# A change to a kernel

A Trainium2 kernel in raw Bass. Each change is traced through the code before it is run; then its result is given, and at the end why.

## The inputs

From the reference program:

~~~python
D_MODEL = 1024
BATCH = 1
SEQ = 512
DEPTH = 1
N_META = 16
N_HEADS = 16
N_KV_HEADS = 4
HEAD_DIM = 64
Q_GROUP = N_HEADS // N_KV_HEADS
WINDOW = 128
BLOCK = 128
SSM_WIDTH = D_MODEL // 2
SSM_GROUP_CH = 16
SSM_GROUPS = SSM_WIDTH // SSM_GROUP_CH
SSM_STATE = 64
N_DIR = 2
DT_MIN = 1e-3
DT_MAX = 1e-1
D_FF = 2816
EPS = 1e-6
NEG = -1e30
ATTN_Q = N_HEADS * HEAD_DIM
ATTN_KV = N_KV_HEADS * HEAD_DIM
SPLITS = [ATTN_Q, ATTN_Q + ATTN_KV, ATTN_Q + 2 * ATTN_KV,
          ATTN_Q + 2 * ATTN_KV + SSM_WIDTH,
          ATTN_Q + 2 * ATTN_KV + SSM_WIDTH + D_MODEL]
IN_COLS = ATTN_Q + 2 * ATTN_KV + SSM_WIDTH + 2 * D_MODEL
kernel_name = "hybrid_s5_swa_macaron_encoder"
~~~

The reference program's inputs, by name, type and shape:

~~~text
x: float32 [1, 512, 1024]
meta_tokens: float32 [16, 1024]
ffn1_norm: float32 [1, 1024]
ffn1_w_gate: float32 [1, 1024, 2816]
ffn1_w_up: float32 [1, 1024, 2816]
ffn1_w_down: float32 [1, 2816, 1024]
mix_norm: float32 [1, 1024]
w_in: float32 [1, 1024, 4096]
ssm_lam_re: float32 [1, 2, 32, 64]
ssm_lam_im: float32 [1, 2, 32, 64]
ssm_log_dt: float32 [1, 2, 32]
ssm_b_re: float32 [1, 2, 32, 64, 16]
ssm_b_im: float32 [1, 2, 32, 64, 16]
ssm_c_re: float32 [1, 2, 32, 16, 64]
ssm_c_im: float32 [1, 2, 32, 16, 64]
ssm_d: float32 [1, 512]
ssm_w_glu: float32 [1, 512, 512]
attn_sink: float32 [1, 16]
w_branch_ssm: float32 [1, 512, 1024]
w_branch_attn: float32 [1, 1024, 1024]
w_out: float32 [1, 1024, 1024]
ffn2_norm: float32 [1, 1024]
ffn2_w_gate: float32 [1, 1024, 2816]
ffn2_w_up: float32 [1, 1024, 2816]
ffn2_w_down: float32 [1, 2816, 1024]
final_norm: float32 [1024]
~~~

## The kernel

This version passes the check below. Parts that the changes do not touch are left out, as marked.

~~~python
import math
from contextlib import ExitStack
import numpy as np
import concourse.bass as bass
from concourse import mybir
F32 = mybir.dt.float32
F32R = mybir.dt.float32r
ALU = mybir.AluOpType
ACT = mybir.ActivationFunctionType
AX = mybir.AxisListType
P = 128
D = 1024
KD = D // P
SEQ, META = 512, 16
T = META + SEQ
# ... lines 16 to 23 left out
GROUPS, STATE, CH = 32, 64, 16
SSM = GROUPS * CH
KS = SSM // P
GB = P // CH
CHUNK = 8
NCH = T // CHUNK
MCH = META // CHUNK
OCH = NCH - MCH
# ... lines 32 to 34 left out
COL_GA = COL_GS + D
# ... lines 36 to 74 left out
class Chain:
    def __init__(self, eng, sem):
        self.eng, self.sem, self.base, self.n = eng, sem, 0, 0
    def __call__(self, ins):
        self.n += 1
        ins.then_inc(self.sem, 1)
        self.eng.wait_ge(self.sem, self.base + self.n)
    def loop(self, i, steps, first=0):
        self.start, self.n = self.n, self.n - first * steps
        self.base, self.steps, self.first = i * steps, steps, first
    def end_loop(self, times):
        done = self.n - self.start + self.first * self.steps
        assert done == self.steps, (done, self.steps)
        self.base, self.n = 0, self.start + times * self.steps
def build(nc, x, meta_tokens, ffn1_norm, ffn1_w_gate, ffn1_w_up, ffn1_w_down, mix_norm, w_in,
# ... lines 90 to 93 left out
    with ExitStack() as ctx:
        def sb(name, shape, dt=F32, stack=ctx):
            return stack.enter_context(nc.sbuf_tensor(name, shape, dt))
        def sem(name):
            return ctx.enter_context(nc.semaphore(name))
# ... lines 99 to 104 left out
        y_nat = final_area[:, KD * T:KD * T + 4 * D].rearrange("p (t n) -> p t n", t=4)
# ... lines 106 to 121 left out
        PS = ctx.enter_context(nc.psum_tensor("PS", [P, 8, 512], F32))
# ... lines 123 to 130 left out
        Y = diag_row[:, 0:SEQ].rearrange("p (g k) -> p g k", g=GB)
        y1, arg = ssum[:, 0:SEQ], sq[:, 0:SEQ]
        dist_made, dist = diag_row[:, 0:DIST], shared[:, 0:DIST]
        power_tmp = [diag_row[:, (3 + q) * P:(4 + q) * P] for q in (0, 1)]
        with ExitStack() as s0:
            x_nat = sb("x_nat", [P, 4, D], stack=s0)
            m_nat = sb("m_nat", [META, D], stack=s0)
        ffn_mem = []
        for n in (1, 2):
            with ExitStack() as s1:
                ffn_mem.append(dict(
                    gh=sb(f"g_hi{n}", [P, KF, T if n == 1 else SEQ], F32R, s1),
                    gl=sb(f"g_lo{n}", [P, KF, T if n == 1 else SEQ], F32R, s1), t1=gate_buf, t2=up_buf))
# ... lines 144 to 168 stand in the diff
            yah = sb("yah", [P, KD, SEQ], F32R, s2)
            yal = sb("yal", [P, KD, SEQ], F32R, s2)
            with ExitStack() as s3:
                sc = sb("sc", [P, 2, QG, META + 3 * WINDOW], stack=s3)
                mx = sb("mx", [P, 2, QG], stack=s3)
                negm = sb("negm", [P, 2, QG], stack=s3)
                sk = sb("sk", [P, 2, QG], stack=s3)
                den = sb("den", [P, 2, QG], stack=s3)
                rs = sb("rs", [P, 2, QG], stack=s3)
                pt = sb("pt", [P, 2, 3, QG, P], stack=s3)
                ptm = sb("ptm", [META, 2, QG, P], stack=s3)
            ysh = sb("ysh", [P, KS, SEQ], F32R, s2)
            ysl = sb("ysl", [P, KS, SEQ], F32R, s2)
            with ExitStack() as s3:
                zh = sb("zh", [P, KS, SEQ], F32R, s3)
                zl = sb("zl", [P, KS, SEQ], F32R, s3)
                sig = sb("sig", [P, 2, SEQ], stack=s3)
                ysf = sb("ysf", [P, 2, SEQ], stack=s3)
            with ExitStack() as s3:
                mgh = sb("mgh", [P, KD, SEQ], F32R, s3)
                mgl = sb("mgl", [P, KD, SEQ], F32R, s3)
        u_dram = nc.dram_tensor("u_regroup", [KS, GB, CH, CHUNK, NCH], F32, kind="Internal").ap()
        y_dram = nc.dram_tensor("y_regroup", [KS, CHUNK, CH, GB, OCH], F32, kind="Internal").ap()
        dist_dram = nc.dram_tensor("dist", [P, DIST], F32, kind="Internal").ap()
        x_loaded, const_loaded, consts_made = sem("x_loaded"), sem("const_loaded"), sem("consts_made")
        w_loaded = [sem("w_loaded0"), sem("w_loaded1")]
        w_hi, w_lo, chunk_done = sem("w_hi"), sem("w_lo"), sem("chunk_done")
        chain_sem, pool_chain = sem("dve_chain"), sem("pool_chain")
        x_tr = sem("x_transposed")
        meta_in = sem("meta_in")
        dist_iota, dist_abs, dist_ready = sem("dist_iota"), sem("dist_abs"), sem("dist_ready")
        dist_out, dist_in = sem("dist_out"), sem("dist_in")
        late_loaded = sem("late_loaded")
        sp_paced = sem("sp_paced")
        norms = [{k: sem(f"{k}_{n}") for k in ("h_ready", "sq_ready", "xh_ready", "sum_ready", "xl_ready",
                                               "ssq_mm", "var_ready", "rcol_ready", "diag_ready",
                                               "bcast_mm", "rstd_ready")} for n in range(4)]
        ups = [{k: sem(f"{k}_{n}") for k in ("gate_mm", "gate_scaled", "silu_done", "up_scaled",
                                             "gg_ready", "gh_ready", "gl_ready")} for n in (1, 2)]
        out_mm = sem("out_mm")
        u_mm, u_ready = sem("u_mm"), sem("u_ready")
# ... lines 210 to 216 stand in the diff
            "toep_in", "u_in", "sin_mm", "sin_ev", "sx_ready", "y_mm", "y_ev", "y_in", "gelu_arg",
            "gelu_exp", "z_ready"))
        (proj_mm, proj_ev, s_mm, sc_done, negm_ready, exp_done, p_ready, t_mm, pt_act, pt_dve, pv_mm,
         yah_ready, yal_ready) = (sem(n) for n in (
            "proj_mm", "proj_ev", "s_mm", "sc_done", "negm_ready", "exp_done", "p_ready", "t_mm", "pt_act",
            "pt_dve", "pv_mm", "yah_ready", "yal_ready"))
        zh_ready, zl_ready, glu_mm, glu_sig, ysf_ready, ysh_ready, ysl_ready = (sem(n) for n in (
            "zh_ready", "zl_ready", "glu_mm", "glu_sig", "ysf_ready", "ysh_ready", "ysl_ready"))
        gates_mm, branch_mm, gates_scaled, gates_sig, mg_ready, mgh_ready, mgl_ready = (sem(n) for n in (
            "gates_mm", "branch_mm", "gates_scaled", "gates_sig", "mg_ready", "mgh_ready", "mgl_ready"))
        hg_ready, fin_mm, fin_act, fin_dve, stored = (sem(n) for n in (
            "hg_ready", "fin_mm", "fin_act", "fin_dve", "stored"))
        block = ctx.enter_context(nc.Block())
        def halves(base_bank, wide):
            if wide:
                return [(PS[:, base_bank + a, 0:HALF], slice(a * HALF, (a + 1) * HALF)) for a in (0, 1)]
            return [(PS[:, base_bank, 0:SEQ], slice(META, T))]
# ... lines 234 to 248 left out
        def _(sp):
            def weight_chunk(c, parts, settle=False):
                sp.wait_ge(w_lo, c.plus(OPEN - 1))
                if settle:
                    sp.sem_inc(sp_paced, 1)
                for n, (dst, src) in enumerate(parts):
                    inc = 16 if n + 1 < len(parts) else LOAD - 16 * n
                    sp.dma_start(dst, src).then_inc(w_loaded[c.slot], inc)
# ... lines 257 to 259 left out
                nk = w.shape[0] // P
                return wraw[:, c.slot, t0:t0 + nk, :], kview(w)[:, :, ds(col, P)]
            def ffn_stream(c_up, c_down, wg, wu, wd):
                with sp.Fori(0, KF // 2) as i:
                    for j in (0, 1):
                        c, col = At(c_up + j, i, 2), i * (2 * P) + j * P
                        weight_chunk(c, [tiles_of(c, 0, wg, col), tiles_of(c, KD, wu, col)])
                with sp.Fori(0, KD // 2) as i:
                    for j in range(4):
                        c = At(c_down + j, i, 4)
                        k0 = (j % 2) * (KF // 2)
                        src = kview(wd)[:, k0:k0 + KF // 2, ds(i * (2 * P) + (j // 2) * P, P)]
# ... lines 272 to 278 stand in the diff
            win = w_in[0]
            for j in range(KS // 2):
                c, col = At(C_U + j), COL_U + 2 * j * P
                weight_chunk(c, [tiles_of(c, 0, win, col), tiles_of(c, KD, win, col + P)])
            def att_chunk(a, j):
                c = At(C_ATT + 4 * a + j)
                if j < 2:
                    weight_chunk(c, [tiles_of(c, 0, win, (COL_K, COL_V)[j] + a * P)])
                else:
                    weight_chunk(c, [
                        (wraw[:, c.slot, t * KD:(t + 1) * KD, b * DH:(b + 1) * DH],
                         kview(win)[:, :, ds((2 * QG * a + b * QG + 2 * (j - 2) + t) * DH, DH)])
                        for t in (0, 1) for b in (0, 1)])
            def state_params(i):
                for ri, c_par in enumerate((ssm_c_re, ssm_c_im)):
                    for dr in (0, 1):
                        sp.dma_start(c_raw[:, ri, dr * STATE:(dr + 1) * STATE],
                                     c_par[0, dr].rearrange("g c p -> (g c) p")[ds(i * P, P), :]
                                     ).then_inc(ssm_in, 16)
                for ri, b_par in enumerate((ssm_b_re, ssm_b_im)):
                    for dr in (0, 1):
                        sp.dma_start(b_raw[dr * STATE:(dr + 1) * STATE, ri],
                                     b_par[0, dr].rearrange("g p c -> p g c")[:, ds(i * GB, GB), :]
                                     ).then_inc(ssm_in, 16)
            sp.wait_ge(chunk_done, C_U + OPEN)
# ... lines 304 to 306 left out
            sp.wait_ge(u_ready, KS)
            sp.dma_start(u_dram.rearrange("b g c s k -> (g c) b (s k)"),
                         uT[:].rearrange("p b s k -> p b (s k)")).then_inc(u_out, 16)
            def load_u(i):
                for s in range(CHUNK):
                    sp.dma_start(U[s * CH:(s + 1) * CH, :, :],
                                 u_dram[ds(i, 1)].rearrange("o g c s k -> s c (o g) k")[s]).then_inc(u_in, 16)
            def ssm_batch(i, more):
                if more:
                    sp.wait_ge(kernels_ready, i + 1)
                    sp.sem_inc(sp_paced, 1)
                    state_params(i + 1)
                sp.wait_ge(krow_ev, i * 5 + 5)
                for s in range(CHUNK):
                    c0 = (CHUNK - 1 - s) * CH
                    sp.dma_start(toep[s * CH:(s + 1) * CH, :, :], krow[:, :, c0:c0 + P]).then_inc(toep_in, 16)
                if not more:
                    sp.wait_ge(kernels_ready, KS)
                    sp.wait_ge(dist_out, 16)
                    sp.dma_start(dist, dist_dram).then_inc(dist_in, 16)
                sp.wait_ge(y_ev, i + 1)
                sp.sem_inc(sp_paced, 1)
                sp.dma_start(y_dram[ds(i, 1)].rearrange("o t c g k -> (o t c) (g k)"),
                             Y.rearrange("p g k -> p (g k)")).then_inc(y_out, 16)
                if more:
                    load_u(i + 1)
                sp.wait_ge(y_out, i * 16 + 16)
                sp.sem_inc(sp_paced, 1)
                for g in range(GB):
                    sp.dma_start(yT[g * CH:(g + 1) * CH, :].rearrange("c (t k) -> c t k", t=CHUNK),
                                 y_dram[ds(i, 1)].rearrange("o t c g k -> g c (o t) k")[g]).then_inc(y_in, 16)
            sp.wait_ge(u_out, 16)
# ... lines 339 to 342 left out
            with sp.Fori(0, KS - 1) as i:
# ... lines 344 to 350 left out
            with sp.Fori(0, KD // 2) as i:
                col_end = sp.snap(i * (2 * P) + 2 * P)
# ... lines 353 to 361 left out
            with sp.Fori(0, KD // 4) as i:
# ... lines 363 to 366 left out
            for t in range(4):
                sp.wait_ge(fin_act, t + 1)
                sp.wait_ge(fin_dve, t + 1)
                sp.dma_start(out[0, t * P:(t + 1) * P, :], y_nat[:, t, :]).then_inc(stored, 16)
            sp.wait_ge(stored, 64)
# ... lines 372 to 485 left out
        def _(pe):
            def passes(bank, wide, c, t0, nk, hi, lo, k0, first, last, wait_k=None):
                outs = halves(bank, wide)
                for k in range(nk):
# ... lines 490 to 492 left out
                    for n, (w, xt) in enumerate(todo):
                        for ps, tok in outs:
                            if xt.shape[-1] == SEQ:
                                tok = slice(0, SEQ)
                            ins = pe.matmul(ps, w[:, c.slot, t0 + k, :], xt[:, k0 + k, tok],
                                            start=first and k == 0 and n == 0,
# ... lines 499 to 551 left out
                        pe.wait_ge(norms[2 * n + 1]["h_ready"], At(m, i, 2).plus(OPEN - 1))
                        for h in (0, 1):
                            c = At(c_down + 2 * m + h, i, 4)
                            chunk_ready(c)
                            pe.wait_ge(s["gl_ready"], KF if h else KF // 2)
                            passes(4 * m, wide, c, 0, KF // 2, g["gh"], g["gl"], h * (KF // 2),
                                   h == 0, h == 1).then_inc(chunk_done, 1)
            pe.sem_inc(chunk_done, OPEN)
            pe.sem_inc(pv_mm, OPEN)
            pe.wait_ge(consts_made, 4)
            pe.wait_ge(x_loaded, 32)
            for k in range(KD):
                ins = pe.transpose(PS[:, 0, k * META:(k + 1) * META], m_nat[:, k * P:(k + 1) * P],
# ... lines 565 to 570 stand in the diff
                    ins = pe.transpose(PS[:, (k + 1) % 8, t * P:(t + 1) * P],
                                       x_nat[:, t, k * P:(k + 1) * P], ident[:])
                ins.then_inc(x_tr, 1)
            pe.wait_ge(norms[0]["h_ready"], KD + OPEN)
            ffn(0, C_UP1, C_DOWN1, True)
            F, B = slice(0, STATE), slice(STATE, P)
            def c_transposes(i, bank, col):
                pe.wait_ge(ssm_in, i * 128 + 128)
                for ri in (0, 1):
                    ins = pe.transpose(PS[:, bank, col + ri * P:col + (ri + 1) * P], c_raw[:, ri, :], ident[:])
                ins.then_inc(ct_mm, 1)
            def w1_transposes(i):
                pe.wait_ge(w1t_ready, i + 1)
                for ri in (0, 1):
                    for g in range(GB):
                        ins = pe.transpose(PS[:, 2 * ri + g // 4, (g % 4) * P:(g % 4 + 1) * P],
# ... lines 587 to 595 stand in the diff
                ins.then_inc(sin_mm, 1)
                pe.wait_ge(kernels_ready, i + 1)
                pe.wait_ge(sin_ev, i * 8 + 8)
                for g in range(GB):
# ... lines 600 to 605 stand in the diff
                        for q, ri in ((0, 0), (2, 1)):
                            ins = pe.matmul(o, bb[part, q, g, :],
# ... lines 608 to 623 stand in the diff
                    pe.wait_ge(krow_ev, i * 5 + 5)
                    w1_transposes(i + 1)
            def project(a):
                c = At(C_ATT + 4 * a)
                chunk_ready(c)
                passes(4, True, c, 0, KD, xh, xl, 0, True, True).then_inc(chunk_done, 1)
                c = At(C_ATT + 4 * a + 1)
                chunk_ready(c)
                for t in range(5):
                    t0 = 0 if t == 0 else META + (t - 1) * P
                    o = PS[:, 6 + t // 4, (t % 4) * P:(t % 4 + 1) * P]
                    for k in range(KD):
# ... lines 636 to 639 left out
                if a == 0:
                    w1_transposes(0)
                    pe.wait_ge(w1_ev, 2)
# ... lines 643 to 652 left out
            for j in range(KS // 2):
                c = At(C_U + j)
                chunk_ready(c)
                for t in (0, 1):
# ... lines 657 to 660 left out
                    if bt == 0:
                        sum_squares(1)
                        c_transposes(0, 5, 0)
# ... lines 664 to 673 left out
            def groups_of(a):
                def scores(gi, heads):
                    n, b = groups[gi]
                    part = slice(b * DH, (b + 1) * DH)
# ... lines 678 to 699 left out
                def values(gi):
                    n, b = groups[gi]
                    kb = max(n - 1, 0)
                    pe.wait_ge(pt_act, a * 16 + (2 * gi + 3))
                    pe.wait_ge(pt_dve, a * 24 + (3 * gi + 4))
                    if b == 0:
                        pe.wait_ge(yah_ready, a * 4 + (n - 1 + OPEN))
                        pe.wait_ge(yal_ready, a * 4 + (n - 1 + OPEN))
                    o = PS[b * DH:(b + 1) * DH, 0 if n % 2 else 3, :]
                    for j in range(blocks(n)):
                        pe.matmul(o, vt[:, 1 + kb + j, b * DH:(b + 1) * DH],
                                  pt[:, gi % 2, j].rearrange("p r q -> p (r q)"), start=j == 0, stop=False)
                    pe.matmul(o, vt[0:META, 0, b * DH:(b + 1) * DH],
                              ptm[:, gi % 2].rearrange("p r q -> p (r q)"), start=False, stop=True
# ... lines 714 to 719 stand in the diff
                        values(gi - 1)
                    if gi < last_group:
# ... lines 722 to 728 stand in the diff
            groups_of(1)
            c = At(C_GLU)
            chunk_ready(c)
            pe.wait_ge(yah_ready, 8 + OPEN)
            pe.wait_ge(yal_ready, 8 + OPEN)
            for m in range(KS):
                ins = passes(m, False, c, m * KS, KS, zh, zl, 0, True, True, zl_ready if m == 0 else None)
            ins.then_inc(chunk_done, 1)
            pe.wait_ge(ysh_ready, KS)
            with pe.Fori(0, KD // 2) as i:
                for j in (0, 1):
                    pe.wait_ge(mg_ready, At(j, i, 2).plus(OPEN - 1))
# ... lines 741 to 779 left out
        def _(act):
# ... lines 781 to 786 left out
            def norm_step(n, m, wide):
                s = norms[n]
                cols = slice(0, T) if wide else slice(META, T)
# ... lines 790 to 862 left out
            def c_transposed(i, bank, col):
                act.wait_ge(ct_mm, i + 1)
                act.activation(cT[:].rearrange("p a n -> p (a n)"), PS[:, bank, col:col + 2 * P], ACT.Copy
                               ).then_inc(ct_ev, 1)
            def input_to_state(i):
                act.wait_ge(w1t_mm, i + 1)
                for ri in (0, 1):
                    act.activation(w1[:, ri].rearrange("p (a g) n -> p a (g n)", a=2),
                                   PS[:, 2 * ri:2 * ri + 2, :], ACT.Copy).then_inc(w1_ev, 1)
            def gelu_factor(i):
                act.wait_ge(gelu_arg, i + 1)
                act.activation(arg, arg, ACT.Sigmoid, scale=2.0 * math.sqrt(2.0 / math.pi)
                               ).then_inc(gelu_exp, 1)
            def ssm_batch(i, first, more):
                act.wait_ge(sin_mm, i + 1)
                for ri in (0, 1):
                    for half in (0, 1):
                        part = slice(half * STATE, (half + 1) * STATE)
                        o = sin_[part, ri, :, ::-1] if half else sin_[part, ri]
                        for q in (0, 1):
                            act.activation(o[:, 4 * q:4 * q + 4, :],
                                           PS[part, 4 + 2 * ri + q, 0:4 * NCH].rearrange("p (g k) -> p g k", g=4),
# ... lines 885 to 890 stand in the diff
                for q in range(4):
                    lag0 = 0 if q < 2 else 8
# ... lines 893 to 900 stand in the diff
                    input_to_state(i + 1)
            split_hi(At(C_U + 1))
            c_transposed(0, 5, 0)
            rstd_out(1)
            act.sem_inc(pt_act, 1)
            act.sem_inc(yah_ready, OPEN)
            for j in range(4):
                split_hi(At(C_ATT + j))
            input_to_state(0)
            split_hi(At(C_ATT + 4))
            ssm_batch(0, True, True)
# ... lines 912 to 918 stand in the diff
                for r in range(QG):
                    tile = sc[:, gi % 2, r, 0:width(n)]
                    act.activation(tile, tile, ACT.Exp, bias=negm[:, gi % 2, r:r + 1],
                                   accum_out=rs[:, gi % 2, r:r + 1])
                act.activation(sk[:, gi % 2], sk[:, gi % 2], ACT.Exp).then_inc(exp_done, 1)
            def prob_tiles(a, gi):
                n, b = groups[gi]
                act.wait_ge(pv_mm, a * 8 + gi + 1)
                for r in (0, 2):
                    act.wait_ge(t_mm, a * 32 + (4 * gi + r + 1))
                    act.activation(pt[:, gi % 2, 0:blocks(n), r, :],
                                   PS[:, prob_bank(r), 0:blocks(n) * P].rearrange("p (j q) -> p j q", q=P), ACT.Copy
# ... lines 931 to 933 left out
                act.wait_ge(pv_mm, a * 8 + gi + 1 + OPEN)
                act.activation(yah[:, a * 4:a * 4 + QG, n * P:(n + 1) * P],
                               PS[:, 0 if n % 2 else 3, :].rearrange("p (r q) -> p r q", r=QG), ACT.Copy
                               ).then_inc(yah_ready, 1)
            for a in (0, 1):
                if a == 1:
                    for j in range(4):
                        split_hi(At(C_ATT + 5 + j))
                for gi in range(-1, last_group + 2):
                    if 0 <= gi <= last_group:
                        prob_tiles(a, gi)
                    if gi > 0 and groups[gi - 1][1] == 1:
# ... lines 946 to 951 stand in the diff
            split_hi(At(C_MERGE))
            act.wait_ge(chunk_done, At(C_GLU).plus(1 + OPEN))
            for m in range(KS):
                if m >= 2:
                    act.wait_ge(ysf_ready, m - 1)
                act.activation(sig[:, m % 2], PS[:, m, :], ACT.Sigmoid).then_inc(glu_sig, 1)
                act.wait_ge(ysf_ready, m + 1)
                act.activation(ysh[:, m], ysf[:, m % 2], ACT.Copy).then_inc(ysh_ready, 1)
            with act.Fori(0, KD // 2) as i:
                for j in (0, 1):
                    m = At(j, i, 2)
                    split_hi(At(C_MERGE + 2 * j + 1, i, 4))
# ... lines 964 to 982 left out
        def _(ve):
# ... lines 984 to 990 left out
            def norm_step(n, m, wide):
                s = norms[n]
                cols = slice(0, T) if wide else slice(META, T)
# ... lines 994 to 1007 left out
            def token_var(n):
# ... lines 1009 to 1011 left out
                ve.tensor_scalar(var[:], src, 1.0 / D, EPS, ALU.mult, ALU.add).then_inc(s["var_ready"], 1)
# ... lines 1013 to 1075 left out
            ve.sem_inc(w_lo, OPEN)
            norm_start(0)
            ve.wait_ge(dist_iota, 1)
            band = dist_made[:, META:DIST - META]
            ve.scalar_tensor_tensor(out=band, in0=band, scalar=-1.0, in1=band, op0=ALU.mult, op1=ALU.max
                                    ).then_inc(dist_abs, 1)
            ve.wait_ge(x_tr, 1)
            ve.tensor_copy(hT[:, :, 0:META], PS[:, 0, 0:KD * META].rearrange("p (k n) -> p k n", k=KD)
                           ).then_inc(meta_in, 1)
            ve.wait_ge(const_loaded, 80)
            for k in range(KD):
                ve.wait_ge(x_tr, k + 2)
# ... lines 1088 to 1094 stand in the diff
            def tt(o, x0, x1, op):
                link(ve.tensor_tensor(o, x0, x1, op))
            def ts(o, x0, s1, op0, s2=None, op1=None):
                if op1 is None:
                    link(ve.tensor_scalar(o, x0, s1, None, op0))
                else:
                    link(ve.tensor_scalar(o, x0, s1, s2, op0, op1))
            def stt(o, x0, s, x1, op0, op1):
                link(ve.scalar_tensor_tensor(out=o, in0=x0, scalar=s, in1=x1, op0=op0, op1=op1))
            def cmul(o, x0, x1, tmp, conj=False):
                ve.tensor_tensor(o[0], x0[0], x1[0], ALU.mult)
                ve.tensor_tensor(tmp[0], x0[1], x1[1], ALU.mult)
                ve.tensor_tensor(o[1], x0[0], x1[1], ALU.mult)
                tt(tmp[1], x0[1], x1[0], ALU.mult)
                ve.tensor_tensor(o[0], o[0], tmp[0], ALU.add if conj else ALU.subtract)
                tt(o[1], o[1], tmp[1], ALU.subtract if conj else ALU.add)
            F, B = slice(0, STATE), slice(STATE, P)
            big = [P, GB, CHUNK, CH]
            long = [t[:].rearrange("p a n -> p (a n)") for t in (ta, tb)]
# ... lines 1114 to 1121 stand in the diff
                cmul([bb[:, 0], bb[:, 1]], coef, [b_raw[:, 0], b_raw[:, 1]],
                     [t[:, 0, 0:P].rearrange("p (g c) -> p g c", g=GB) for t in (ta, tb)])
                ts(bb[:, 2], bb[:, 1], -1.0, ALU.mult)
                cmul([w1t[:, 0], w1t[:, 1]],
                     [bpw[:, q, gs].unsqueeze(3).to_broadcast(big) for q in (0, 1)],
                     [bb[:, q].unsqueeze(2).to_broadcast(big) for q in (0, 1)], t4)
                ve.sem_inc(w1t_ready, 1)
            def phases(i):
                gs = ds(i * GB, GB)
                es = [P, GB, 9, 8]
                ua, ub = table(UA), table(UB)
                cmul([E[:, q].rearrange("p g (j l) -> p g j l", j=9) for q in (0, 1)],
                     [ua[q][:, :, gs].rearrange("p j g -> p g j").unsqueeze(3).to_broadcast(es) for q in (0, 1)],
                     [ub[q][:, 0:8, gs].rearrange("p l g -> p g l").unsqueeze(2).to_broadcast(es) for q in (0, 1)],
                     [t[:, 0:GB * 72].rearrange("p (g j l) -> p g j l", g=GB, j=9) for t in long])
                link(ve.tensor_copy(decay[:], prm[:, R8, gs].unsqueeze(2).to_broadcast([P, GB, NCH])))
                link(ve.memset(decay[:, :, 0:1], 0.0))
# ... lines 1139 to 1145 stand in the diff
                     t4)
                ve.sem_inc(kernels_ready, 1)
            def gelu_out(i):
                ve.wait_ge(gelu_exp, i + 1)
                zi = uT[:, ds(i, 1)].rearrange("p o s k -> p (o s k)")[:, 0:SEQ]
                ve.tensor_tensor(zi, y1, arg, ALU.mult).then_inc(z_ready, 1)
            def ssm_batch(i, first, more):
                def gk(t, q):
                    return t[:, q].rearrange("p (g k) -> p g k", g=GB)
                ve.wait_ge(sin_ev, i * 8 + 8)
                e = [E[:, q, :, 0:NCH] for q in (0, 1)]
                cmul([gk(ta, 0), gk(tb, 0)], e, [sin_[:, 0], sin_[:, 1]], [gk(ta, 1), gk(tb, 1)], conj=True)
# ... lines 1158 to 1161 left out
                ve.tensor_tensor(gk(ta, 0), e[0], sin_[:, 0], ALU.mult)
                ve.tensor_tensor(gk(ta, 1), e[1], sin_[:, 1], ALU.mult)
                ve.tensor_tensor(gk(tb, 0), e[0], sin_[:, 1], ALU.mult)
                tt(gk(tb, 1), e[1], sin_[:, 0], ALU.mult)
                for part, dst, src in ((F, slice(0, OCH), slice(1, OCH + 1)),
                                       (B, slice(OCH - 2, None, -1), slice(0, OCH - 1))):
                    ve.tensor_tensor(sx[part, 0, :, dst], gk(ta, 0)[part, :, src], gk(ta, 1)[part, :, src],
                                     ALU.subtract)
                    ins = ve.scalar_tensor_tensor(out=sx[part, 1, :, dst], in0=gk(tb, 0)[part, :, src], scalar=-1.0,
                                                  in1=gk(tb, 1)[part, :, src], op0=ALU.mult, op1=ALU.subtract)
                ins.then_inc(sx_ready, 1)
                ve.wait_ge(sx_ready, i + 1)
# ... lines 1174 to 1182 stand in the diff
                ui = uT[:, ds(i, 1)].rearrange("p o s k -> p (o s) k")
                def sk3(t):
                    return t.rearrange("p (s k) -> p s k", s=CHUNK)
                stt(sk3(y1), ui[:, :, MCH:NCH], dskip[:, ds(i, 1)], sk3(yT[:]), ALU.mult, ALU.add)
                tt(arg, y1, y1, ALU.mult)
                ts(arg, arg, 0.044715, ALU.mult, 1.0, ALU.add)
                ve.tensor_tensor(arg, arg, y1, ALU.mult).then_inc(gelu_arg, 1)
            ve.wait_ge(powers_ready, 1)
            ve.memset(sx[:], 0.0)
            link(ve.reciprocal(prm[:, DEN], prm[:, DEN]))
            tt(prm[:, CR], prm[:, CR], prm[:, DEN], ALU.mult)
            tt(prm[:, CI], prm[:, CI], prm[:, DEN], ALU.mult)
            pw = table(PW)
            for q in (0, 1):
                def place(dst, part, order):
                    return ve.tensor_copy(dst[part, q].rearrange("p g i -> p i g"), pw[q][part, order])
                place(cpw, F, slice(1, 9))
                place(cpw, B, slice(8, 0, -1))
                place(bpw, F, slice(7, None, -1))
                ins = place(bpw, B, slice(0, 8))
            link(ins)
            token_var(1)
            split_lo(At(C_U + 1))
            token_diag(1)
            ve.wait_ge(norms[1]["rstd_ready"], 1)
# ... lines 1208 to 1214 stand in the diff
                    ve.wait_ge(u_mm, bt // 2 + 1)
                for hf in (0, 1):
                    ins = ve.tensor_tensor(
                        uT[:, bt, :, hf * (NCH // 2):(hf + 1) * (NCH // 2)].rearrange("p s k -> p k s"),
                        PS[:, 2 * bt + hf, 0:HALF].rearrange("p (k s) -> p k s", s=CHUNK),
                        rstd_b[:, hf * HALF:(hf + 1) * HALF].rearrange("p (k s) -> p k s", s=CHUNK), ALU.mult)
                ins.then_inc(u_ready, 1)
            def projected(a):
                split_lo(At(C_ATT + 4 * a + 1))
                ve.wait_ge(chunk_done, At(C_ATT + 4 * a).plus(1 + OPEN))
                ve.tensor_tensor(kT[:].rearrange("p (h n) -> p h n", h=2), psum_of(4, True),
                                 rstd_b[:].rearrange("p (h n) -> p h n", h=2), ALU.mult).then_inc(proj_ev, 1)
# ... lines 1227 to 1239 left out
                        ve.wait_ge(chunk_done, At(C_ATT + 4 * a + 2 + r // 2).plus(1 + OPEN))
                    else:
                        ve.wait_ge(proj_mm, a * 2 + r // 2 + 1)
                    ve.scalar_tensor_tensor(out=qT[:, r, :], in0=PS[:, r, :], scalar=DH ** -0.5,
                                            in1=rstd_b[:, META:T], op0=ALU.mult, op1=ALU.mult
                                            ).then_inc(proj_ev, 1)
                    if r == 1:
                        split_lo(At(C_ATT + 4 * a + 4))
            projected(0)
            ssm_batch(0, True, True)
            with ve.Fori(1, KS - 1) as i:
                link.loop(i, SSM_STEPS, first=1)
# ... lines 1252 to 1258 stand in the diff
            ve.sem_inc(sc_done, OPEN)
            ve.sem_inc(pt_dve, 1)
            ve.sem_inc(yal_ready, OPEN)
            groups = [(n, b) for n in range(NBLK) for b in (0, 1)]
            def biased(a, gi, heads):
                n, b = groups[gi]
                d0 = META + P if n == 0 else 0
                for r in heads:
                    ve.wait_ge(s_mm, a * 32 + (4 * gi + r + 1))
                    h = a * 8 + QG * b + r
                    ve.scalar_tensor_tensor(out=sc[:, gi % 2, r, 0:width(n)], in0=dist[:, d0:d0 + width(n)],
                                            scalar=negslope[:, h:h + 1], in1=PS[:, 4 + r % 2, 0:width(n)],
# ... lines 1271 to 1299 left out
            def result(a, gi):
                n, b = groups[gi]
                ve.wait_ge(yah_ready, a * 4 + (n + 1 + OPEN))
                rows = (slice(None), slice(a * 4, a * 4 + QG), slice(n * P, (n + 1) * P))
                ve.tensor_tensor(yal[rows], PS[:, 0 if n % 2 else 3, :].rearrange("p (r q) -> p r q", r=QG),
                                 as_f32(yah[rows]), ALU.subtract).then_inc(yal_ready, 1)
            for a in (0, 1):
                if a == 1:
                    projected(1)
                for gi in range(-1, last_group + 2):
                    if gi < last_group:
                        biased(a, gi + 1, (0, 1))
                    if 0 <= gi <= last_group:
                        normalised(a, gi)
                    if gi < last_group:
                        biased(a, gi + 1, (2, 3))
                        maxima(a, gi + 1)
                    if 0 <= gi <= last_group:
# ... lines 1318 to 1323 stand in the diff
                ve.wait_ge(zh_ready, bt + 1)
                ve.tensor_tensor(zl[:, bt], z_of(bt), as_f32(zh[:, bt]), ALU.subtract).then_inc(zl_ready, 1)
            split_lo(At(C_MERGE))
            for m in range(KS):
                ve.wait_ge(glu_sig, m + 1)
                if m >= 2:
                    ve.wait_ge(ysh_ready, m - 1)
                ve.tensor_tensor(ysf[:, m % 2].rearrange("p (k t) -> p t k", t=CHUNK),
                                 z_of(m).rearrange("p (t k) -> p t k", t=CHUNK),
                                 sig[:, m % 2].rearrange("p (t k) -> p t k", t=CHUNK), ALU.mult).then_inc(ysf_ready, 1)
                ve.wait_ge(ysh_ready, m + 1)
                ve.tensor_tensor(ysl[:, m], ysf[:, m % 2], as_f32(ysh[:, m]), ALU.subtract).then_inc(ysl_ready, 1)
# ... lines 1336 to 1399 left out
~~~

## The check

Each version is built for the chip and then run in the instruction-level simulator with its race detector on. The run must end, and the outputs must be finite and agree with the reference within bounds. A version can fail by a data race, a semaphore race, a deadlock, NaN or inf, wrong values, a read of memory that it has not written, or a refusal by the build. The simulator fills memory that was never written with NaN and refuses most reads of bytes that still belong to an earlier tile.

## Change 1, to the kernel above

~~~diff
--- before.py
+++ after.py
@@ -144,25 +144,25 @@
         with ExitStack() as s2:
             uT = sb("uT", [P, KS, CHUNK, NCH], stack=s2)
             with ExitStack() as s3:
+                cp = sb("cp", [P, 2, GB, CHUNK, CH], stack=s3)
+                toep = sb("toep", [P, GB, P], stack=s3)
+                U = sb("U", [P, GB, NCH], stack=s3)
+                sx = sb("sx", [P, 2, GB, OCH], stack=s3)
+                yT = sb("yT", [P, CHUNK * OCH], stack=s3)
+                krow = sb("krow", [CH, GB, 15 * CH], stack=s3)
+                bb = sb("bb", [P, 3, GB, CH], stack=s3)
+                cT = sb("cT", [P, 2, P], stack=s3)
+                c_raw = sb("c_raw", [P, 2, P], stack=s3)
+                b_raw = sb("b_raw", [P, 2, GB, CH], stack=s3)
                 cpw = sb("cpw", [P, 2, GROUPS, CHUNK], stack=s3)
                 bpw = sb("bpw", [P, 2, GROUPS, CHUNK], stack=s3)
-                c_raw = sb("c_raw", [P, 2, P], stack=s3)
-                cT = sb("cT", [P, 2, P], stack=s3)
-                b_raw = sb("b_raw", [P, 2, GB, CH], stack=s3)
-                bb = sb("bb", [P, 3, GB, CH], stack=s3)
-                cp = sb("cp", [P, 2, GB, CHUNK, CH], stack=s3)
                 w1t = sb("w1t", [P, 2, GB, CHUNK, CH], stack=s3)
                 w1 = sb("w1", [P, 2, GB, P], stack=s3)
-                toep = sb("toep", [P, GB, P], stack=s3)
-                krow = sb("krow", [CH, GB, 15 * CH], stack=s3)
-                U = sb("U", [P, GB, NCH], stack=s3)
                 E = sb("E", [P, 2, GB, 72], stack=s3)
                 decay = sb("decay", [P, GB, NCH], stack=s3)
                 sin_ = sb("sin_", [P, 2, GB, NCH], stack=s3)
                 ta = sb("ta", [P, 2, GB * NCH], stack=s3)
                 tb = sb("tb", [P, 2, GB * NCH], stack=s3)
-                sx = sb("sx", [P, 2, GB, OCH], stack=s3)
-                yT = sb("yT", [P, CHUNK * OCH], stack=s3)
                 kT = sb("kT", [P, T], stack=s3)
                 vt = sb("vt", [P, 5, P], stack=s3)
                 qT = sb("qT", [P, QG, SEQ], stack=s3)
@@ -210,7 +210,7 @@
         lam_tr, powers_ready = sem("lam_tr"), sem("powers_ready")
         act_small, act_small_done = sem("act_small"), sem("act_small_done")
         lam_dt = sem("lam_dt")
-        u_out, y_out = sem("u_out"), sem("y_out")
+        u_out, y_out, state_mm = sem("u_out"), sem("y_out"), sem("state_mm")
         (ssm_in, ct_mm, ct_ev, kernels_ready, krow_mm, krow_ev, w1t_ready, w1t_mm, w1_ev, toep_in, u_in,
          sin_mm, sin_ev, sx_ready, y_mm, y_ev, y_in, gelu_arg, gelu_exp, z_ready) = (sem(n) for n in (
             "ssm_in", "ct_mm", "ct_ev", "kernels_ready", "krow_mm", "krow_ev", "w1t_ready", "w1t_mm", "w1_ev",
@@ -272,7 +272,9 @@
                         weight_chunk(c, [(wraw[:, c.slot, 0:6, :], src[:, 0:6, :]),
                                          (wraw[:, c.slot, 6:11, :], src[:, 6:11, :])])
             sp.dma_start(m_nat[:], meta_tokens).then_inc(x_loaded, 16)
-            sp.dma_start(x_nat[:], x[0].rearrange("(t p) n -> p t n", p=P)).then_inc(x_loaded, 16)
+            for half in (slice(0, D // 2), slice(D // 2, D)):
+                sp.dma_start(x_nat[:, :, half], x[0].rearrange("(t p) n -> p t n", p=P)[:, :, half]
+                             ).then_inc(x_loaded, 16)
             sp.wait_ge(dist_ready, 1)
             sp.dma_start(dist_dram, dist_made).then_inc(dist_out, 16)
             ffn_stream(C_UP1, C_DOWN1, ffn1_w_gate[0], ffn1_w_up[0], ffn1_w_down[0])
@@ -565,6 +567,8 @@
                                    ident[0:META, 0:META])
             ins.then_inc(x_tr, 1)
             for k in range(KD):
+                if k == KD // 2:
+                    pe.wait_ge(x_loaded, 48)
                 if k == KD - 1:
                     pe.wait_ge(meta_in, 1)
                 for t in range(4):
@@ -587,9 +591,9 @@
                                            w1t[:, ri, g].rearrange("p s c -> p (s c)"), ident[:])
                 ins.then_inc(w1t_mm, 1)
             def ssm_batch(i, more):
-                pe.wait_ge(w1_ev, i * 2 + 2)
                 pe.wait_ge(u_in, i * 128 + 128)
                 for ri in (0, 1):
+                    pe.wait_ge(w1_ev, i * 2 + 1 + ri)
                     for g in range(GB):
                         ins = pe.matmul(PS[:, 4 + 2 * ri + g // 4, (g % 4) * NCH:(g % 4 + 1) * NCH],
                                         w1[:, ri, g, :], U[:, g, :], start=True, stop=True)
@@ -600,6 +604,8 @@
                     for q, ri in ((0, 0), (2, 1)):
                         pe.matmul(PS[0:CH, 1, g * CH:(g + 1) * CH], bb[:, q, g, :], cT[:, ri, g * CH:(g + 1) * CH],
                                   start=ri == 0, stop=ri == 1)
+                if more:
+                    c_transposes(i + 1, 2, 0)
                 for g in range(GB):
                     for bank, part, i0 in ((4 + g // 4, B, 1), (6 + g // 4, F, 0)):
                         o = PS[0:CH, bank, (g % 4) * 7 * CH:(g % 4 + 1) * 7 * CH]
@@ -608,16 +614,17 @@
                                             cp[part, ri, g, i0:i0 + 7, :].rearrange("p i c -> p (i c)"),
                                             start=ri == 0, stop=ri == 1)
                 ins.then_inc(krow_mm, 1)
-                if more:
-                    c_transposes(i + 1, 2, 0)
-                pe.wait_ge(toep_in, i * 128 + 128)
+                def y_of(g):
+                    return PS[:, 0, g * OCH:(g + 1) * OCH]
                 pe.wait_ge(sx_ready, i + 1)
                 for g in range(GB):
-                    o = PS[:, 0, g * OCH:(g + 1) * OCH]
-                    pe.matmul(o, toep[:, g, :], U[:, g, MCH:NCH], start=True, stop=False)
                     for ri in (0, 1):
-                        ins = pe.matmul(o, cp[:, ri, g].rearrange("p i c -> p (i c)"), sx[:, ri, g, :],
-                                        start=False, stop=ri == 1)
+                        ins = pe.matmul(y_of(g), cp[:, ri, g].rearrange("p i c -> p (i c)"), sx[:, ri, g, :],
+                                        start=ri == 0, stop=False)
+                ins.then_inc(state_mm, 1)
+                pe.wait_ge(toep_in, i * 128 + 128)
+                for g in range(GB):
+                    ins = pe.matmul(y_of(g), toep[:, g, :], U[:, g, MCH:NCH], start=False, stop=True)
                 ins.then_inc(y_mm, 1)
                 if more:
                     pe.wait_ge(y_ev, i + 1)
@@ -714,6 +721,8 @@
                               ).then_inc(pv_mm, 1)
                 pe.wait_ge(proj_ev, a * 6 + 6)
                 for gi in range(-1, last_group + 2):
+                    if (a, gi) == (0, 0):
+                        pe.wait_ge(y_ev, KS)
                     if gi < last_group:
                         scores(gi + 1, (0, 1))
                     if gi > 0:
@@ -722,7 +731,7 @@
                         scores(gi + 1, (2, 3))
                     if 0 <= gi <= last_group:
                         transposes(gi)
-            pe.wait_ge(y_ev, KS)
+            pe.wait_ge(krow_ev, KS * 5)
             groups_of(0)
             pe.wait_ge(sc_done, 32 + OPEN)
             project(1)
@@ -885,6 +894,8 @@
                                            ACT.Copy).then_inc(sin_ev, 1)
                 if not first:
                     gelu_factor(i - 1)
+                if more:
+                    c_transposed(i + 1, 2, 0)
                 act.wait_ge(krow_mm, i + 1)
                 act.activation(krow[:, :, 7 * CH:8 * CH], PS[0:CH, 1, 0:P].rearrange("p (g n) -> p g n", g=GB),
                                ACT.Copy).then_inc(krow_ev, 1)
@@ -893,8 +904,6 @@
                     act.activation(krow[:, 4 * (q % 2):4 * (q % 2) + 4, lag0 * CH:(lag0 + 7) * CH],
                                    PS[0:CH, 4 + q, 0:28 * CH].rearrange("p (g n) -> p g n", g=4), ACT.Copy
                                    ).then_inc(krow_ev, 1)
-                if more:
-                    c_transposed(i + 1, 2, 0)
                 act.wait_ge(y_mm, i + 1)
                 act.activation(Y.rearrange("p g k -> p (g k)"), PS[:, 0, :], ACT.Copy).then_inc(y_ev, 1)
                 if more:
@@ -912,7 +921,6 @@
             with act.Fori(1, KS - 1) as i:
                 ssm_batch(i, False, True)
             ssm_batch(KS - 1, False, False)
-            gelu_factor(KS - 1)
             def exps(a, gi):
                 n, b = groups[gi]
                 act.wait_ge(negm_ready, a * 8 + gi + 1)
@@ -946,6 +954,9 @@
                         result(a, gi - 1)
                     if gi < last_group:
                         exps(a, gi + 1)
+                    if (a, gi) == (0, -1):
+                        gelu_factor(KS - 1)
+            act.wait_ge(z_ready, KS)
             for bt in range(KS):
                 act.activation(zh[:, bt], uT[:, bt].rearrange("p s k -> p (s k)")[:, 0:SEQ], ACT.Copy
                                ).then_inc(zh_ready, 1)
@@ -1088,7 +1099,7 @@
                 ve.tensor_copy(hT[:, k, META:T], PS[:, (k + 1) % 8, :]).then_inc(norms[0]["h_ready"], 1)
                 if k > 0:
                     norm_step(0, At(k - 1), True)
-                if k == 4:
+                if k == 1:
                     split_lo(At(0))
             norm_step(0, At(KD - 1), True)
             ffn(0, C_UP1, C_DOWN1, True)
@@ -1114,8 +1125,10 @@
             t4 = [t[:, 0:GB * P].rearrange("p (g s c) -> p g s c", g=GB, s=CHUNK) for t in long]
             def table(k):
                 return [prm[:, k + 9 * q:k + 9 * q + 9] for q in (0, 1)]
-            def input_kernels(i):
+            def input_kernels(i, again):
                 gs = ds(i * GB, GB)
+                if again:
+                    ve.wait_ge(krow_mm, i)
                 ve.wait_ge(ct_ev, i + 1)
                 ve.wait_ge(ssm_in, i * 128 + 128)
                 coef = [prm[:, k, gs].unsqueeze(2).to_broadcast([P, GB, CH]) for k in (CR, CI)]
@@ -1139,7 +1152,7 @@
             def output_kernels(i, again):
                 gs = ds(i * GB, GB)
                 if again:
-                    ve.wait_ge(y_mm, i)
+                    ve.wait_ge(state_mm, i)
                 cmul([cp[:, 0], cp[:, 1]],
                      [cpw[:, q, gs].unsqueeze(3).to_broadcast(big) for q in (0, 1)],
                      [cT[:, q].rearrange("p (g c) -> p g c", g=GB).unsqueeze(2).to_broadcast(big) for q in (0, 1)],
@@ -1174,9 +1187,11 @@
                 if not first:
                     gelu_out(i - 1)
                 if more:
-                    input_kernels(i + 1)
+                    input_kernels(i + 1, True)
                     phases(i + 1)
                     output_kernels(i + 1, True)
+                    gelu_in(i, first)
+            def gelu_in(i, first):
                 ve.wait_ge(y_in, i * 128 + 128)
                 if not first:
                     ve.wait_ge(z_ready, i)
@@ -1208,7 +1223,7 @@
             for bt in range(KS):
                 if bt == 2:
                     split_lo(At(C_ATT))
-                    input_kernels(0)
+                    input_kernels(0, False)
                 if bt % 2:
                     ve.wait_ge(chunk_done, At(C_U + bt // 2).plus(1 + OPEN))
                 else:
@@ -1252,7 +1267,6 @@
                 ssm_batch(i, False, True)
             link.end_loop(KS - 2)
             ssm_batch(KS - 1, False, False)
-            gelu_out(KS - 1)
             ve.wait_ge(late_loaded, 64)
             ts(negsink[:], negsink[:], -1.0, ALU.mult)
             ve.wait_ge(dist_in, 16)
@@ -1318,6 +1332,10 @@
                         prob_tiles(a, gi)
                     if gi > 0 and groups[gi - 1][1] == 1:
                         result(a, gi - 1)
+                    if (a, gi) == (0, -1):
+                        gelu_in(KS - 1, False)
+                    if (a, gi) == (0, 0):
+                        gelu_out(KS - 1)
             def z_of(bt):
                 return uT[:, bt].rearrange("p s k -> p (s k)")[:, 0:SEQ]
             for bt in range(KS):
~~~

### Trace

1. The diff, hunk by hunk.
- Allocation: the s3 buffers are reordered (cp, toep, U, sx, yT, krow, bb, cT, c_raw, b_raw now come first). yah, yal, sc and pt later overlay them.
- New semaphore `state_mm`.
- SP: the x_nat load becomes two column halves, both on `x_loaded`.
- PE prologue: a new wait `x_loaded` 48 at k == 4.
- PE ssm_batch: the `w1_ev` wait is taken per ri. `c_transposes(i + 1, 2, 0)` moves ahead of the lag matmuls. In bank 0, all state matmuls now come first, then all toep matmuls.
- PE attention: the `y_ev` KS wait moves to gi == 0, and `krow_ev` KS*5 replaces it in front.
- ACT: c_transposed moves before the `krow_mm` wait, the last gelu_factor moves into attention, and a `z_ready` wait is added.
- DVE: split_lo(At(0)) moves to k == 1. input_kernels waits on krow_mm and output_kernels on state_mm. gelu_in is split off, and its last call and the last gelu_out move into attention.

2. Overlay, in bytes from the s3 start. cp 0–8192, toep to 12288, U to 14400, sx to 18496, yT to 20544, krow to 28224, bb to 29760, cT to 30784, c_raw to 31808, b_raw to 32832, cpw to 34880, bpw to 36928, w1t to 45120, w1 to 53312, E to 57920, decay to 60032, sin_ to 64256. yah is 0–16384, yal 16384–32768, sc 32768–45568, the five statistics to 45728, pt to 58016, ptm to 62112. Early scores write sc over the tail of b_raw, cpw, bpw, w1t and the start of w1. The last PE reader of w1 is the sin matmul, and DVE passed `ve.wait_ge(sin_ev, i * 8 + 8)` long before `biased`. yT lies under yal, whose first write is `result(0, 1)` at gi = 2, after gelu_in at gi = -1 on the same engine with linked waits. The placement holds.

3. The load. Before, two DMAs added 16 each and `pe.wait_ge(x_loaded, 32)` meant both. Now SP issues three with no wait between them: `m_nat` (+16), `x_nat[:, :, 0:512]` (+16) and `x_nat[:, :, 512:1024]` (+16). PE still does `pe.wait_ge(x_loaded, 32)`, then transposes m_nat, then k = 0..3 from the first half. It waits for 48 only at k == 4. Can 32 be reached without the first half? The Trainium skill's DMA page says completion is not FIFO per issuing engine, and that two in-flight DMAs sharing a semaphore can let a threshold pass before the earlier one has landed. For example, m_nat 16 plus the second half's 16 make 32 with no first-half increment. So can eight first-half increments plus eight second-half ones on top of m_nat's 16.

4. Does anything else order the halves? The two dma_start calls sit in one Python loop with no `sp.wait_ge(x_loaded, ...)` between. The next printed SP wait is on dist_ready. No printed line splits the semaphore. PE has no other wait before `pe.transpose(PS[:, (k + 1) % 8, ...], x_nat[:, t, k * P:(k + 1) * P], ...)` at k = 0. The wait for 32 can thus be met by different increments: a semaphore race, with a stale read of x_nat or m_nat behind it. The later wait for 48 is the full sum and is sound.

5. Per-ri `w1_ev`. ACT evacuates ri 0 then ri 1, each incrementing; 2i+1 covers w1[:, 0] and 2i+2 covers w1[:, 1]. Banks 2 and 3 are evacuated by the second, which precedes c_transposes into bank 2. Closed.

6. c_transposes(i + 1) early. It waits ssm_in (i+1)*128+128. SP issues state_params(i + 1) after kernels_ready i+1, before its krow_ev wait, so no cycle forms. cT is rewritten by ACT after ct_mm i+2. The bank 1 matmuls that read the old cT precede those transposes on PE, and matmuls complete in program order. Lag matmuls read bb and cp only. bb is rewritten in input_kernels(i + 1, True) after `krow_mm` ≥ i+1, which covers the lag readers.

7. cp against state_mm. output_kernels(i + 1) waits state_mm ≥ i+1, whose increment rides on the last state matmul; toep matmuls do not read cp. The order holds.

8. Bank 0 accumulation. For g = 0: ri 0 with start=True, ri 1 adds to columns 0–63. For g = 1, ri 0 again has start=True into columns 64–127 of the same bank and partitions. By the Trainium skill's PSUM page, `first_mm` clears written bits of the whole 2 KiB bank in the quadrants written. After g = 7 only columns 448–511 have bits set. The second loop then runs `pe.matmul(y_of(g), toep..., start=False, stop=True)`: at g = 0 the bits are clear, so it overwrites and the state term is lost. The same holds at g = 3 and through g = 6; only g = 7 adds. The old code closed each g before starting the next. On a chip, seven of eight groups per batch come out finite and wrong in y. This is a second fault, certain on any schedule, but far later in the run.

9. Attention waits. scores(0) now run before y_ev KS. They use banks 4 and 5, which `krow_ev` KS*5 frees. The values bank 0 comes later, past y_ev at gi == 0. The scores lines themselves are left out.

10. Deadlock check at the tail. DVE at gi = -1: biased and maxima, then gelu_in waits y_in 512 (KS = 4). PE issued the y matmuls before scores; ACT's y_ev copy precedes exps; SP then regroups. ACT's exps(0,0) needs negm_ready 1, given before gelu_in. gelu_factor then waits gelu_arg 4, and DVE's gelu_out at gi = 0 waits gelu_exp 4. No cycle.

11. Link counts. A looped batch still calls gelu_in, so the links per trip do not change. The last gelu_in's links fall after end_loop in static order. `z_ready` KS protects ACT's read of uT for zh. The split_lo(At(0)) move touches only weight slots; its body is left out.

12. Weighing. Two faults stand. The bank 0 groups would give wrong values on a chip, but they come far later in the run. The ambiguous wait `x_loaded` ≥ 32 is met at the start, on PE's first transposes, and its ambiguity follows from three unordered in-flight DMAs on one semaphore whatever the timing. With the race detector on, the forecast is a semaphore race reported first.

Verdict before the run: it fails with a semaphore race (chance of passing: 3 in 100).

### Result

The version failed with a semaphore race.

~~~text
SemaphoreRace: PE (I-866) waits for semaphore $100 x_loaded >= 32, which can be met by SP (I-52) (incremented it to 16), SP (I-53) (incremented it to 32) and also by SP (I-53) (incremented it to 32), SP (I-54) (incremented it to 48): on hardware the wait may pass after either.
~~~

## Why change 1 failed

Another version passed the same check. Against the failing version:

~~~diff
--- before.py
+++ after.py
@@ -194,6 +194,7 @@
         w_loaded = [sem("w_loaded0"), sem("w_loaded1")]
         w_hi, w_lo, chunk_done = sem("w_hi"), sem("w_lo"), sem("chunk_done")
         chain_sem, pool_chain = sem("dve_chain"), sem("pool_chain")
+        x_late = sem("x_late")
         x_tr = sem("x_transposed")
         meta_in = sem("meta_in")
         dist_iota, dist_abs, dist_ready = sem("dist_iota"), sem("dist_abs"), sem("dist_ready")
@@ -272,9 +273,9 @@
                         weight_chunk(c, [(wraw[:, c.slot, 0:6, :], src[:, 0:6, :]),
                                          (wraw[:, c.slot, 6:11, :], src[:, 6:11, :])])
             sp.dma_start(m_nat[:], meta_tokens).then_inc(x_loaded, 16)
-            for half in (slice(0, D // 2), slice(D // 2, D)):
+            for half, done in ((slice(0, D // 2), x_loaded), (slice(D // 2, D), x_late)):
                 sp.dma_start(x_nat[:, :, half], x[0].rearrange("(t p) n -> p t n", p=P)[:, :, half]
-                             ).then_inc(x_loaded, 16)
+                             ).then_inc(done, 16)
             sp.wait_ge(dist_ready, 1)
             sp.dma_start(dist_dram, dist_made).then_inc(dist_out, 16)
             ffn_stream(C_UP1, C_DOWN1, ffn1_w_gate[0], ffn1_w_up[0], ffn1_w_down[0])
@@ -568,7 +569,7 @@
             ins.then_inc(x_tr, 1)
             for k in range(KD):
                 if k == KD // 2:
-                    pe.wait_ge(x_loaded, 48)
+                    pe.wait_ge(x_late, 16)
                 if k == KD - 1:
                     pe.wait_ge(meta_in, 1)
                 for t in range(4):
@@ -620,11 +621,12 @@
                 for g in range(GB):
                     for ri in (0, 1):
                         ins = pe.matmul(y_of(g), cp[:, ri, g].rearrange("p i c -> p (i c)"), sx[:, ri, g, :],
-                                        start=ri == 0, stop=False)
+                                        start=g == 0 and ri == 0, stop=False)
                 ins.then_inc(state_mm, 1)
                 pe.wait_ge(toep_in, i * 128 + 128)
                 for g in range(GB):
-                    ins = pe.matmul(y_of(g), toep[:, g, :], U[:, g, MCH:NCH], start=False, stop=True)
+                    ins = pe.matmul(y_of(g), toep[:, g, :], U[:, g, MCH:NCH], start=False,
+                                    stop=g == GB - 1)
                 ins.then_inc(y_mm, 1)
                 if more:
                     pe.wait_ge(y_ev, i + 1)
~~~

SP starts three DMAs that each add 16 to `x_loaded`: `m_nat[:]`, then the two column halves of `x_nat`. No printed line between them waits. PE's `pe.wait_ge(x_loaded, 32)` must mean that `m_nat` and the first half have landed, but any 32 of the 48 increments meet it.

The message names two sets for I-866: I-52 with I-53, and I-53 with I-54. The printed order makes these likely `m_nat`, first half and second half. The second set leaves out `m_nat`, which PE transposes first. The mix without the first half is open by the same arithmetic.

The same wait was sound in the passing kernel, where only two DMAs added to the semaphore, so 32 was the whole sum. The later wait for 48 is also whole.

The repair cures the fault: `x_late` takes the second half's increments, `pe.wait_ge(x_late, 16)` guards k == 4, and 32 again needs every increment on `x_loaded`.

The rule, that completion is not FIFO per issuing engine and that DMAs in flight on one semaphore can fill each other's counts, comes from the Trainium skill's "DMA: Bandwidth & Descriptors". By that page a chip could transpose stale data, so it would be harmed too (not run).

The trace in hindsight. The forecast was right. Steps 3 and 4 decided it: three DMAs, a sum of 48, a wait for 32 and no wait between them. Step 3's example omits the first half; the message's second set omits `m_nat`. Both are open. One sentence of step 4 is too wide: it says that PE has no other wait before the k = 0 transposes, but `pe.wait_ge(consts_made, 4)` is printed just before the `x_loaded` wait. No printed line ties that wait to the three DMAs, so the conclusion stands.

The result settles which fault is met first. Step 8's fault, per-group `start=ri == 0` clearing bank 0 before the `toep` matmuls, was not reached (not run). The passing version lacks it: `start=g == 0 and ri == 0` clears once.

Step 9 rests partly on left-out scores lines, step 10 on the left-out body of `maxima`, step 11 on that of `split_lo`.

To carry over. When one DMA is split so that more transfers add to the same semaphore, check that each wait equals the full sum of the increments that can be in flight at that point, or that each increment left out is ordered after the wait or after the increments that the wait counts. Without that order, a wait for part of the sum names no particular transfer.
